# A change to a kernel

A Trainium2 kernel in Tile. Each change is traced through the code before it is run; then its result is given, and at the end why.

## The reference

~~~python
import jax, jax.numpy as jnp
from jax import lax
import numpy as np
D_MODEL = 1024
BATCH = 1
SEQ = 1024
DEPTH = 1
GRID_W = 64
CTX_LEN = 256
D_MIX = D_MODEL
D_ATTN = D_MIX // 2
D_CONV = D_MIX - D_ATTN
HEAD_DIM = 64
N_HEADS = D_ATTN // HEAD_DIM
WIN_H = 8
WIN_W = 16
CONV_K = 3
ROPE_THETA = 10000.0
RMS_EPS = 1e-6
SPLIT_POINTS = (D_ATTN, 2 * D_ATTN, 3 * D_ATTN, 4 * D_ATTN,
                4 * D_ATTN + D_CONV, 4 * D_ATTN + 2 * D_CONV, 4 * D_ATTN + 3 * D_CONV)
D_IN = 4 * D_ATTN + 4 * D_CONV
kernel_name = "hybrid_natten_shortconv_dit_block"
def rmsnorm(x, g):
    xf = x.astype(jnp.float32)
    y = xf * lax.rsqrt(jnp.mean(xf * xf, axis=-1, keepdims=True) + RMS_EPS)
    return (y * g.astype(jnp.float32)).astype(x.dtype)
def adaln(cond, w_ada, b_ada):
    m = jax.nn.silu(cond) @ w_ada + b_ada
    return jnp.split(m, 3, axis=-1)
def heads(t):
    return t.reshape(*t.shape[:-1], N_HEADS, HEAD_DIM)
def axial_rope(t, n_cols):
    S = t.shape[1]
    nf = HEAD_DIM // 4
    inv = ROPE_THETA ** (-jnp.arange(nf, dtype=jnp.float32) / nf)
    pos = jnp.arange(S, dtype=jnp.int32)
    row = (pos // n_cols).astype(jnp.float32)
    col = (pos % n_cols).astype(jnp.float32)
    ang = jnp.stack([row[:, None] * inv, col[:, None] * inv], axis=1)
    cos = jnp.cos(ang)[:, None, :, None, :]
    sin = jnp.sin(ang)[:, None, :, None, :]
    tf = t.astype(jnp.float32).reshape(*t.shape[:-1], 2, 2, nf)
    rot = jnp.stack([-tf[..., 1, :], tf[..., 0, :]], axis=-2)
    return (tf * cos + rot * sin).reshape(t.shape).astype(t.dtype)
def neighbourhood_attention(q, k, v, kc, vc, rpb):
    Bn, S, H, Dh = q.shape
    rows = S // GRID_W
    wh = min(WIN_H, rows)
    scale = Dh ** -0.5
    q_plain = q.reshape(Bn, rows, GRID_W, H, Dh)
    q_rot = axial_rope(q, GRID_W).reshape(Bn, rows, GRID_W, H, Dh)
    k_rot = axial_rope(k, GRID_W).reshape(Bn, rows, GRID_W, H, Dh)
    v_g = v.reshape(Bn, rows, GRID_W, H, Dh)
    qi = jnp.arange(rows)
    row_start = jnp.clip(qi - wh // 2, 0, rows - wh)
    row_idx = row_start[:, None] + jnp.arange(wh)[None, :]
    k_rows = k_rot[:, row_idx]
    v_rows = v_g[:, row_idx]
    cols = jnp.arange(GRID_W)
    col_start = jnp.clip(cols - WIN_W // 2, 0, GRID_W - WIN_W)
    col_valid = (cols[None, :] >= col_start[:, None]) & (cols[None, :] < col_start[:, None] + WIN_W)
    dr = row_idx - qi[:, None] + (WIN_H - 1)
    dc = jnp.clip(cols[None, :] - cols[:, None] + (WIN_W - 1), 0, 2 * WIN_W - 2)
    bias = rpb[:, dr[:, None, :, None], dc[None, :, None, :]].astype(jnp.float32)
    s_lat = jnp.einsum('biqhd,birkhd->bhiqrk', q_rot, k_rows,
                       preferred_element_type=jnp.float32) * scale + bias
    s_lat = jnp.where(col_valid[:, None, :], s_lat, -jnp.inf)
    s_ctx = jnp.einsum('biqhd,blhd->bhiql', q_plain, kc,
                       preferred_element_type=jnp.float32) * scale
    n_lat = wh * GRID_W
    s = jnp.concatenate([s_lat.reshape(*s_lat.shape[:4], n_lat), s_ctx], axis=-1)
    p = jax.nn.softmax(s, axis=-1).astype(v.dtype)
    p_lat = p[..., :n_lat].reshape(s_lat.shape)
    p_ctx = p[..., n_lat:]
    o = (jnp.einsum('bhiqrk,birkhd->biqhd', p_lat, v_rows)
         + jnp.einsum('bhiql,blhd->biqhd', p_ctx, vc))
    return o.reshape(Bn, S, H * Dh)
def context_attention(qc, kc, vc):
    Bn, L, H, Dh = qc.shape
    s = jnp.einsum('blhd,bmhd->bhlm', qc, kc, preferred_element_type=jnp.float32) * (Dh ** -0.5)
    p = jax.nn.softmax(s, axis=-1).astype(vc.dtype)
    return jnp.einsum('bhlm,bmhd->blhd', p, vc).reshape(Bn, L, H * Dh)
def centred_short_conv(u, w, b):
    L = u.shape[1]
    pad = CONV_K // 2
    up = jnp.pad(u, ((0, 0), (pad, pad), (0, 0)))
    y = b
    for i in range(CONV_K):
        y = y + up[:, i:i + L] * w[i]
    return y
def gated_short_conv(u, bg, cg, zc, conv_w, conv_b):
    return bg * centred_short_conv(cg * u, conv_w, conv_b) * jax.nn.silu(zc)
def hybrid_layer(x, ctx, c, c_ctx, w_ada, b_ada, norm_g, w_in, q_norm_g, k_norm_g,
                 rpb, conv_w, conv_b, w_out, update_ctx):
    shift, scale, gate = adaln(c, w_ada, b_ada)
    shift_c, scale_c, gate_c = adaln(c_ctx, w_ada, b_ada)
    h = rmsnorm(x, norm_g) * (1 + scale[:, None]) + shift[:, None]
    hc = rmsnorm(ctx, norm_g) * (1 + scale_c) + shift_c
    q, k, v, za, u, bg, cg, zc = jnp.split(h @ w_in, SPLIT_POINTS, axis=-1)
    q = rmsnorm(heads(q), q_norm_g)
    k = rmsnorm(heads(k), k_norm_g)
    if update_ctx:
        qc, kc, vc, zac, uc, bgc, cgc, zcc = jnp.split(hc @ w_in, SPLIT_POINTS, axis=-1)
    else:
        kc, vc = jnp.split(hc @ w_in[:, D_ATTN:3 * D_ATTN], 2, axis=-1)
    kc = rmsnorm(heads(kc), k_norm_g)
    vc = heads(vc)
    attn = neighbourhood_attention(q, k, heads(v), kc, vc, rpb) * jax.nn.silu(za)
    conv = gated_short_conv(u, bg, cg, zc, conv_w, conv_b)
    x_new = x + gate[:, None] * (jnp.concatenate([attn, conv], axis=-1) @ w_out)
    if update_ctx:
        qc = rmsnorm(heads(qc), q_norm_g)
        attn_c = context_attention(qc, kc, vc) * jax.nn.silu(zac)
        conv_c = gated_short_conv(uc, bgc, cgc, zcc, conv_w, conv_b)
        ctx_new = ctx + gate_c * (jnp.concatenate([attn_c, conv_c], axis=-1) @ w_out)
    else:
        ctx_new = ctx
    return x_new, ctx_new
def setup_inputs(seed: int = 0) -> dict:
    key = jax.random.key(seed)
    ks = jax.random.split(key, 14)
    f32 = jnp.float32
    x = jax.random.normal(ks[0], (BATCH, SEQ, D_MODEL), f32)
    c = jax.random.normal(ks[1], (BATCH, D_MODEL), f32)
    ctx = jax.random.normal(ks[2], (BATCH, CTX_LEN, D_MODEL), f32)
    c_ctx = jax.random.normal(ks[3], (D_MODEL,), f32)
    w_ada = jax.random.normal(ks[4], (DEPTH, D_MODEL, 3 * D_MODEL), f32) * (0.5 * D_MODEL ** -0.5)
    b_ada = jax.random.normal(ks[5], (DEPTH, 3 * D_MODEL), f32) * 0.01
    norm_g = 1.0 + 0.1 * jax.random.normal(ks[6], (DEPTH, D_MODEL), f32)
    w_in = jax.random.normal(ks[7], (DEPTH, D_MODEL, D_IN), f32) * D_MODEL ** -0.5
    q_norm_g = 1.0 + 0.1 * jax.random.normal(ks[8], (DEPTH, HEAD_DIM), f32)
    k_norm_g = 1.0 + 0.1 * jax.random.normal(ks[9], (DEPTH, HEAD_DIM), f32)
    rpb = 0.1 * jax.random.normal(ks[10], (DEPTH, N_HEADS, 2 * WIN_H - 1, 2 * WIN_W - 1), f32)
    conv_w = jax.random.normal(ks[11], (DEPTH, CONV_K, D_CONV), f32) * CONV_K ** -0.5
    conv_b = 0.01 * jax.random.normal(ks[12], (DEPTH, D_CONV), f32)
    w_out = jax.random.normal(ks[13], (DEPTH, D_MIX, D_MODEL), f32) * D_MIX ** -0.5
    return {"x": x, "c": c, "ctx": ctx, "c_ctx": c_ctx, "w_ada": w_ada, "b_ada": b_ada,
            "norm_g": norm_g, "w_in": w_in, "q_norm_g": q_norm_g, "k_norm_g": k_norm_g,
            "rpb": rpb, "conv_w": conv_w, "conv_b": conv_b, "w_out": w_out}
def reference(x, c, ctx, c_ctx, w_ada, b_ada, norm_g, w_in, q_norm_g, k_norm_g,
              rpb, conv_w, conv_b, w_out):
    for l in range(DEPTH):
        x, ctx = hybrid_layer(x, ctx, c, c_ctx, w_ada[l], b_ada[l], norm_g[l], w_in[l],
                              q_norm_g[l], k_norm_g[l], rpb[l], conv_w[l], conv_b[l], w_out[l],
                              update_ctx=(l < DEPTH - 1))
    return x
_drawn_inputs = setup_inputs
def setup_inputs(seed=0):
    import zlib
    import numpy as np
    out = dict(_drawn_inputs(seed))
    spreads = {}
    factors = {'ctx': 6.223,
     'b_ada': 7.052,
     'q_norm_g': 8.0,
     'k_norm_g': 8.0,
     'rpb': 50.423,
     'conv_b': 36.693}
    for name, (base, spread) in spreads.items():
        noise = np.random.default_rng([zlib.crc32(name.encode()), seed]).standard_normal(out[name].shape)
        drawn = base * np.exp(spread * noise) if base else spread * noise
        out[name] = __import__('jax').numpy.asarray(drawn.astype(out[name].dtype))
    for name, factor in factors.items():
        out[name] = (out[name] * factor).astype(out[name].dtype)
    return out
~~~

## The kernel

This version passes the check below. Parts that the changes do not touch are left out, as marked.

~~~python
from contextlib import ExitStack
import numpy as np
import concourse.bacc as bacc
import concourse.bass as bass
import concourse.tile as tile
from concourse import bass_isa, mybir
from concourse.bass_utils import run_bass_kernel_spmd
F32 = mybir.dt.float32
F32R = mybir.dt.float32r
BF16 = mybir.dt.bfloat16
AF = mybir.ActivationFunctionType
ALU = mybir.AluOpType
# ... lines 13 to 15 left out
P = 128
D = 1024
T = 1024
L = 256
KT = D // P
GW, GH = 64, 16
NB = 8
NH, HD = 8, 64
# ... lines 24 to 27 left out
def body(tc, es, x, c, ctxt, c_ctx, w_ada, b_ada, norm_g, w_in, q_g, k_g, rpbr, conv_w, conv_b,
         w_out, cst, out):
    nc = tc.nc
    pe, act, dve, pool, sp = nc.tensor, nc.scalar, nc.vector, nc.gpsimd, nc.sync
    def sbuf(name, side=None, bufs=1):
        kw = {} if side is None else {"side": side}
# ... lines 34 to 36 left out
    def mm3(ps, ah, al, bh, bl, first, last):
        pe.matmul(ps, ah, bh, start=first, stop=False)
        pe.matmul(ps, ah, bl, start=False, stop=False)
        pe.matmul(ps, al, bh, start=False, stop=last)
    dr = es.enter_context(tc.tile_pool(name="dr", bufs=1, space=DRAM))
    hc_d = dr.tile([KT, P, 2 * L], F32, name="hc_d")
    t2_d = dr.tile([8, NH * 31, 24], F32, name="t2_d")
    t3_d = dr.tile([NH, 16, 8, 384], F32, name="t3_d")
    o_d = dr.tile([NPAIR, P, T], F32, name="o_d")
    t_d = dr.tile([4, P, T], F32, name="t_d")
    z_d = dr.tile([KT, P, T], F32, name="z_d")
    g_d = dr.tile([1, D], F32, name="g_d")
    rs_d = dr.tile([NH, 2, 512], F32, name="rs_d")
    ri_d = dr.tile([NH, 2, 512], F32, name="ri_d")
    cp = es.enter_context(sbuf("cp"))
    cs = cp.tile([P, cst.shape[1] - P - 2], F32, name="cs")
    ci = cp.tile([P, P + 2], F32, name="ci")
    sp.dma_start(ci, cst[:, 0:P + 2])
    ident, comb = ci[:, 0:P], ci[0:4, P:P + 2]
    o = 0
    cos_t = cs[:, o:o + 512].rearrange("p (b d) -> p b d", b=NB); o += 512
    sin_t = cs[:, o:o + 512].rearrange("p (b d) -> p b d", b=NB); o += 512
# ... lines 59 to 61 left out
    rows = [(c[0], 8), (c_ctx, 8), (norm_g[0], 8), (b_ada[0, 0:2048], 16),
            (conv_w[0], 12), (conv_b[0], 4)]
    r = 0
    for src, n in rows:
        if len(src.shape) == 2:
            sp.dma_start(vec[r:r + n], src.rearrange("t (a p) -> (t a) p", p=P))
        else:
            sp.dma_start(vec[r:r + n], src.rearrange("(a p) -> a p", p=P))
# ... lines 70 to 82 left out
    hs = ExitStack()
    hpool = hs.enter_context(sbuf("hpool", side="right"))
    hh = [hpool.tile([P, T], F32R, name=f"hh{k}") for k in range(KT)]
    hl = [hpool.tile([P, T], F32R, name=f"hl{k}") for k in range(KT)]
    class Pair:
        pass
    def load_chunk(pp, col, k, bufs=8):
        raw = pp.tile([P, 3, P], F32, name="wr", tag="wr", bufs=2)
        sp.dma_start(raw, bass.AP(w_in.tensor, w_in.offset + (k * P) * 4096 + col,
                                  [[4096, P], [512, 3], [1, P]]))
        raw = raw[:].rearrange("p a b -> p (a b)")
        wh = pp.tile([P, 384], F32R, name="wh", tag="wh", bufs=bufs)
        wl = pp.tile([P, 384], F32R, name="wl", tag="wl", bufs=bufs)
        act.copy(wh, raw)
        dve.tensor_tensor(wl, raw, wh[:].bitcast(F32), ALU.subtract)
        return wh, wl
    def head_rms(pp, ps, qn, n):
        sq = pp.tile([P, 256], F32, name="sq", tag="sq", bufs=2)
        act.activation(sq[:, :n * HD], ps[:, :n * HD], AF.Square)
        ss = pp.tile([P, 4], F32, name="ss", tag="ss", bufs=3)
        dve.tensor_reduce(ss[:, :n], sq[:, :n * HD].rearrange("p (h d) -> p h d", d=HD), AX.X, ALU.add)
        pool.tensor_scalar(ss[:, :n], ss[:, :n], 1.0 / HD, EPS, ALU.mult, ALU.add)
        pool.tensor_tensor(ss[:, :n], ss[:, :n], mhalf[:, :n], ALU.pow)
        for h in range(n):
            dve.scalar_tensor_tensor(qn[:, h * HD:(h + 1) * HD], ps[:, h * HD:(h + 1) * HD],
                                     ss[:, h:h + 1], gqk[:, 1 if n == 2 else h // 2],
                                     ALU.mult, ALU.mult)
    def put_v(vh, vl, ps):
        src = ps.rearrange("p (s d) -> p s d", s=2)
        v2 = vh.rearrange("p (a d) -> p a d", d=HD)[:, 0:3:2]
        l2 = vl.rearrange("p (a d) -> p a d", d=HD)[:, 0:3:2]
        act.copy(v2, src)
        dve.tensor_tensor(l2, src, v2.bitcast(F32), ALU.subtract)
    def put_k(kt, kl, ps, at, n):
        a, b = slice(0, 64), slice(64, P)
        cols = slice(at, at + n)
        act.copy(kt[a, 0, cols], ps[a])
        act.copy(kt[b, 1, cols], ps[b])
        dve.tensor_tensor(kl[a, cols], ps[a], kt[a, 0, cols].bitcast(F32), ALU.subtract)
        dve.tensor_tensor(kl[b, cols], ps[b], kt[b, 1, cols].bitcast(F32), ALU.subtract)
# ... lines 123 to 132 stand in the diff
        dve.tensor_tensor(rot[:].rearrange("p (h d) -> p h d", h=4),
                          qn[:].rearrange("p (h d) -> p h d", h=4),
                          cos_t[:, t:t + 1].broadcast_to([P, 4, HD]), ALU.mult)
        for f in range(2):
            sn = sin_t[:, t].rearrange("p (o a f i) -> p o a f i", o=1, a=2, f=2)[:, :, :, f]
            pool.tensor_tensor(t4[:, :, :, f], q4[:, :, :, 1 - f],
                               sn.broadcast_to([P, 4, 2, 16]), ALU.mult)
        dve.tensor_tensor(rot, rot, tmp, ALU.add)
        return qn, rot
    def put_qk(psT, tag, pr, two, t0):
        pA = psT.tile([P, 2, 2, P], F32, name="trA", tag=tag, bufs=2)
        pB = psT.tile([P, 512], F32, name="trB", tag=tag, bufs=2)
        for i, (qn, rot) in enumerate(two):
            pe.transpose(pA[:, 0, i], rot[:, 0:P], ident)
            pe.transpose(pA[:, 1, i], qn[:, 0:P], ident)
            pe.transpose(pB[:, i * P:(i + 1) * P], rot[:, P:256], ident)
        a, b = slice(0, 64), slice(64, P)
        cols = slice(t0 * P, (t0 + 2) * P)
        src = pA[:].rearrange("p k i d -> p k (i d)")
        act.copy(pr.q[a, :, 0, cols], src[a])
        act.copy(pr.q[b, :, 1, cols], src[b])
        dve.tensor_tensor(pr.q[b, :, 0, cols], src[a], pr.q[a, :, 0, cols].bitcast(F32), ALU.subtract)
        dve.tensor_tensor(pr.q[a, :, 1, cols], src[b], pr.q[b, :, 1, cols].bitcast(F32), ALU.subtract)
        put_k(pr.k, pr.kl, pB[:, :256], t0 * P, 256)
    def ctx_part(pp, psT, pr, ch):
        acc = [psT.tile([P, 512], F32, name="cacc", tag="S", bufs=2) for _ in range(2)]
        for k in range(KT):
            hcs = pp.tile([P, 2, L], F32R, name="hcs", tag="hcs", bufs=3)
            sp.dma_start(hcs[:].bitcast(F32), hc_d[k].rearrange("p (a t) -> p a t", a=2))
            wh, wl = ch[k]
            for i in range(2):
                mm3(acc[i][:, :256], hcs[:, 0, i * P:(i + 1) * P], hcs[:, 1, i * P:(i + 1) * P],
# ... lines 165 to 171 stand in the diff
        put_k(pr.kc, pr.klc, pB[:, :256], 0, 256)
    def proj_tile(psT, ch, t, ks=range(KT), ps=None):
        if ps is None:
            ps = psT.tile([P, 512], F32, name="pacc", tag="SO"[t % 2], bufs=2)
        for k in ks:
            wh, wl = ch[k]
            mm3(ps[:, :384], hh[k][:, t * P:(t + 1) * P], hl[k][:, t * P:(t + 1) * P],
                wh, wl, k == 0, k == KT - 1)
        return ps
    def unit(col):
        raw = uw.tile([P, KT, P], F32, name="uraw", tag="uraw", bufs=1)
        sp.dma_start(raw, w_in[0, :, col:col + P].rearrange("(k p) n -> p k n", p=P))
        wh = uw.tile([P, KT, P], F32R, name="uh", tag="uh", bufs=2)
        wl = uw.tile([P, KT, P], F32R, name="ul", tag="ul", bufs=2)
        act.copy(wh, raw)
        dve.tensor_tensor(wl, raw, wh[:].bitcast(F32), ALU.subtract)
        for half in range(2):
            ps = psm.tile([P, 512], F32, name="pu", tag="U", bufs=2)
            cols = slice(half * 512, (half + 1) * 512)
            for k in range(KT):
                mm3(ps, wh[:, k], wl[:, k], hh[k][:, cols], hl[k][:, cols], k == 0, k == KT - 1)
            yield half, ps
    def blocked(v):
        return v.rearrange("p (b r c) -> p b r c", b=4, r=16)
    def natural(v, half):
        return v.rearrange("p (r b c) -> p b r c", r=16, b=8)[:, 4 * half:4 * half + 4]
    def z_col(f):
        return CZA + f * P if f < 4 else CZC + (f - 4) * P
    def spill_z(f):
        for half, ps in unit(z_col(f)):
            zb = cvp.tile([P, 512], F32, name="zb", tag="ub", bufs=2)
            act.copy(zb, ps)
            sp.dma_start(z_d[f, :, half * 512:(half + 1) * 512], zb)
    def conv_group(i, done=None):
        def halves_of(col):
            return enumerate(done[col]) if done else unit(col + i * P)
        cu = cvp.tile([P, T + 2], F32, name="cu", tag="cu", bufs=1)
        pool.memset(cu[:, 0:1], 0.0)
        pool.memset(cu[:, T + 1:T + 2], 0.0)
        ub = {}
        for half, ps in halves_of(CU):
            ub[half] = cvp.tile([P, 512], F32, name="ub", tag="ub", bufs=2)
            act.copy(ub[half], ps)
        for half, ps in halves_of(CCG):
            dve.tensor_tensor(natural(cu[:, 1:T + 1], half), blocked(ps), blocked(ub[half][:]), ALU.mult)
        cv = cvp.tile([P, T], F32, name="cv", tag="cv", bufs=1)
        pool.tensor_scalar(cv, cu[:, 1:T + 1], cw[:, 4 + i:5 + i], cb[:, i:i + 1], ALU.mult, ALU.add)
        dve.scalar_tensor_tensor(cv, cu[:, 0:T], cw[:, i:i + 1], cv, ALU.mult, ALU.add)
        dve.scalar_tensor_tensor(cv, cu[:, 2:T + 2], cw[:, 8 + i:9 + i], cv, ALU.mult, ALU.add)
        for half, ps in halves_of(CBG):
            tb = cvp.tile([P, 512], F32, name="tb", tag="ub", bufs=2)
            dve.tensor_tensor(blocked(tb[:]), blocked(ps), natural(cv[:], half), ALU.mult)
            sp.dma_start(t_d[i, :, half * 512:(half + 1) * 512], tb)
    uw = es.enter_context(sbuf("uw"))
    cvs = ExitStack()
    cvp = cvs.enter_context(sbuf("cvp"))
    xs = ExitStack()
# ... lines 229 to 231 left out
    xp = xs.enter_context(sbuf("xp", side="right"))
    pst = ExitStack()
    ps0 = pst.enter_context(psum("ps0"))
    pv = ps0.tile([P, 512], F32, name="pv", tag="tr", bufs=8)
    pe.transpose(pv[:, :nvec], vec[:nvec], ident[:nvec, :nvec])
    dve.tensor_copy(vecT, pv[:, :nvec])
    act.activation(c2[:].rearrange("p a k -> p (a k)"), vecT[:, 0:16], AF.Silu)
    dve.tensor_scalar(b1, bsc, 1.0, None, ALU.add)
    c4 = cp.tile([P, KT, 4], F32R, name="c4")
    c4h = c4[:, :, 0:2].rearrange("p k a -> p a k")
    act.copy(c4h, c2)
    dve.tensor_tensor(c4[:, :, 2:4].rearrange("p k a -> p a k"), c2, c4h.bitcast(F32), ALU.subtract)
    def load_slab(k):
        parts = []
        for j in range(2):
            s = sl.tile([P, KT, P], F32, name="slab", tag="slab", bufs=3)
            sp.dma_start(s, bass.AP(w_ada.tensor, w_ada.offset + j * 1024 + k * P,
                                    [[3072, P], [3072 * P, KT], [1, P]]))
            parts.append(s)
        return parts
    def slab_mm(k, parts):
        sh = sl.tile([P, KT, 2, P], F32R, name="slabh", tag="slabh", bufs=1)
        so = sl.tile([P, KT, 2, P], F32R, name="slabl", tag="slabl", bufs=1)
        pr_ = ps0.tile([P, 512], F32, name="pr", tag="tr", bufs=8)
        for j in range(2):
            act.copy(sh[:, :, j], parts[j])
            dve.tensor_tensor(so[:, :, j], parts[j], sh[:, :, j].bitcast(F32), ALU.subtract)
# ... lines 259 to 263 left out
        act.copy(rw, pr_[:4, :256])
        pm = ps0.tile([P, 512], F32, name="pm", tag="tr", bufs=8)
        for j in range(2):
            pe.matmul(pm[:, 2 * j:2 * j + 2], rw[:, j * P:(j + 1) * P], comb,
                      start=(j == 0), stop=(j == 1), skip_group_check=True)
        abk = ab[:, k].rearrange("p (w j) -> p j w", w=2)
        dve.tensor_scalar(abk[:, 0], pm[:, 0:2], bsh[:, k:k + 1], None, ALU.add)
        dve.tensor_scalar(abk[:, 1], pm[:, 2:4], b1[:, k:k + 1], ng[:, k:k + 1], ALU.add, ALU.mult)
    def rms(xtile, n_name):
        sqj = xp.tile([P, D], BF16, name="sqj", tag="sqj", bufs=1)
        ss = xp.tile([P, 1], F32, name="xss", tag="xss", bufs=4)
        act.activation(sqj, xtile, AF.Square, accum_out=ss)
        pool.tensor_scalar(ss, ss, 1.0 / D, EPS, ALU.mult, ALU.add)
        pool.tensor_tensor(ss, ss, mhalf[:, 0:1], ALU.pow)
        dve.tensor_scalar(xtile, xtile, ss, None, ALU.mult)
    slabs = {0: load_slab(0)}
    xT = [xt.tile([P, T], F32, name=f"xT{k}") for k in range(KT)]
    slab_mm(0, slabs[0])
    for g in range(4):
        two = []
        for i in range(2):
            t = 2 * g + i
            xx = xp.tile([P, D], F32, name="xx", tag="xx", bufs=4)
            sp.dma_start(xx, x[0, t * P:(t + 1) * P])
            rms(xx, t)
            two.append(xx)
        for k2 in range(KT // 2):
            pt = ps0.tile([P, 2, 256], F32, name="pt", tag="tr", bufs=8)
            for kk in range(2):
                for i in range(2):
                    k = 2 * k2 + kk
                    pe.transpose(pt[:, kk, i * P:(i + 1) * P], two[i][:, k * P:(k + 1) * P], ident)
            for kk in range(2):
                k = 2 * k2 + kk
                src = pt[:, kk].rearrange("p (r b c) -> p r b c", r=4, b=8)
                dst = xT[k][:].rearrange("p (b r c) -> p r b c", b=8, r=16)[:, 4 * g:4 * g + 4]
                if kk == 0:
                    act.copy(dst, src)
                else:
                    dve.tensor_copy(dst, src)
    sp.dma_start(cs, cst[:, P + 2:])
    gqk = cp.tile([P, 2, HD], F32, name="gqk")
    sp.dma_start(gqk[:, 0], q_g.broadcast_to([P, HD]))
    sp.dma_start(gqk[:, 1], k_g.broadcast_to([P, HD]))
    dve.tensor_scalar(gqk[:, 0], gqk[:, 0], 0.125, None, ALU.mult)
    acc0 = [[ps0.tile([P, 512], F32, name=f"acc{u}{i}", tag="tr", bufs=8) for i in range(2)] for u in range(3)]
    xcs = []
    for k in range(KT):
        if k + 1 < KT:
            slabs[k + 1] = load_slab(k + 1)
        wh, wl = load_chunk(pp0, CU, k, 3)
        dve.tensor_scalar(xT[k], xT[k], ab[:, k, 1:2], ab[:, k, 0:1], ALU.mult, ALU.add)
        act.copy(hh[k], xT[k])
        dve.tensor_tensor(hl[k], xT[k], hh[k][:].bitcast(F32), ALU.subtract)
        if k + 1 < KT:
            slab_mm(k + 1, slabs[k + 1])
        for u in range(3):
            for half in range(2):
                uc, cols = slice(u * P, (u + 1) * P), slice(half * 512, (half + 1) * 512)
                mm3(acc0[u][half], wh[:, uc], wl[:, uc], hh[k][:, cols], hl[k][:, cols], k == 0, k == KT - 1)
    for i in range(2):
        xx = xp.tile([P, D], F32, name="xx", tag="xx", bufs=4)
        sp.dma_start(xx, ctxt[0, i * P:(i + 1) * P])
        rms(xx, 8 + i)
        xcs.append(xx)
    for k2 in range(KT // 2):
        pt = ps0.tile([P, 2, 256], F32, name="pt", tag="tr", bufs=8)
        for kk in range(2):
            k = 2 * k2 + kk
            for i in range(2):
                pe.transpose(pt[:, kk, i * P:(i + 1) * P], xcs[i][:, k * P:(k + 1) * P], ident)
        for kk in range(2):
            k = 2 * k2 + kk
            hcw = xp.tile([P, L], F32, name="hcw", tag="hcw", bufs=2)
            hcs = xp.tile([P, 2, L], F32, name="hco", tag="hco", bufs=2)
            hch = xp.tile([P, L], F32R, name="hch", tag="hch", bufs=2)
            act.activation(hcw, pt[:, kk], AF.Identity, bias=ab[:, k, 2:3], scale=ab[:, k, 3:4])
            act.copy(hch, hcw)
            hcl = xp.tile([P, L], F32R, name="hcl", tag="hcl", bufs=2)
            dve.tensor_tensor(hcl, hcw, hch[:].bitcast(F32), ALU.subtract)
            sp.dma_start(hc_d[k, :, 0:L], hch[:].bitcast(F32))
            sp.dma_start(hc_d[k, :, L:2 * L], hcl[:].bitcast(F32))
    conv_group(0, {u: acc0[n] for n, u in enumerate((CU, CBG, CCG))})
    xs.close()
    pst.close()
    psm = es.enter_context(psum("psm"))
    prs = ExitStack()
    prp = prs.enter_context(sbuf("prp", side="right"))
    pr = Pair()
    pr.q = prp.tile([P, 2, 2, T], F32R, name="q_s")
    pr.k = prp.tile([P, 2, T], F32R, name="k_s")
    pr.kl = prp.tile([P, T], F32R, name="k_l")
    pr.vh = prp.tile([P, NB, 192], F32R, name="v_h")
    pr.vl = prp.tile([P, NB, 192], F32R, name="v_l")
    pr.kc = prp.tile([P, 2, L], F32R, name="kc_s")
    pr.klc = prp.tile([P, L], F32R, name="kc_l")
    pr.vch = prp.tile([P, 2, 192], F32R, name="vc_h")
    pr.vcl = prp.tile([P, 2, 192], F32R, name="vc_l")
    for v, val in ((pr.vh, 1.0), (pr.vl, 0.0), (pr.vch, 1.0), (pr.vcl, 0.0)):
        pool.memset(v[:, :, 64:128].bitcast(F32), val)
    for kc in range(8):
        sp.dma_start(t2_d[kc], bass.AP(rpbr.tensor, rpbr.offset + 7 - kc, [[31, NH * 31], [1, 24]]))
    t2 = t2_d[:]
    for kr in range(16):
# ... lines 368 to 502 stand in the diff
    def gate_part():
        gacc = cvp.tile([P, D], F32, name="gacc", tag="cv", bufs=1)
        pool.memset(gacc, 0.0)
        sp.dma_start(gacc[0:1], b_ada[0:1, 2 * D:3 * D])
        for q in range(8):
            gs = uw.tile([P, KT, P], F32, name="gs", tag="uraw", bufs=1)
            sp.dma_start(gs, bass.AP(w_ada.tensor, w_ada.offset + 2 * D + q * P,
                                     [[3072, P], [3072 * P, KT], [1, P]]))
            ga = gacc[:, q * P:(q + 1) * P]
            for kt in range(KT):
                dve.scalar_tensor_tensor(ga, gs[:, kt], c2[:, 0, kt:kt + 1], ga, ALU.mult, ALU.add)
        for nh in range(2):
            ps = psm.tile([P, 512], F32, name="pgate", tag="U", bufs=2)
            pe.matmul(ps, ones, gacc[:, nh * 512:(nh + 1) * 512], start=True, stop=True)
            gr = cvp.tile([P, 512], F32, name="gr", tag="ub", bufs=2)
            act.copy(gr[0:1], ps[0:1])
            sp.dma_start(g_d[:, nh * 512:(nh + 1) * 512], gr[0:1])
    direct = (1, 2, 3)
    for i in range(4):
        if i:
            conv_group(i)
        spill_z(4 + i)
    gate_part()
    spill_z(0)
    cvs.close()
    op = es.enter_context(sbuf("op"))
    yh = [op.tile([P, T], F32R, name=f"yh{f}") for f in range(KT)]
    yl = [op.tile([P, T], F32R, name=f"yl{f}") for f in range(KT)]
    def load_wo(wp, nh, f):
        raw = op.tile([P, 512], F32, name="woraw", tag="woraw", bufs=2)
        sp.dma_start(raw, w_out[0, f * P:(f + 1) * P, nh * 512:(nh + 1) * 512])
        wh = wp.tile([P, 512], F32R, name=f"woh{f}")
        wl = wp.tile([P, 512], F32R, name=f"wol{f}")
        act.copy(wh, raw)
        dve.tensor_tensor(wl, raw, wh[:].bitcast(F32), ALU.subtract)
        return wh, wl
    gate = op.tile([P, D], F32, name="gate")
    sp.dma_start(gate, g_d.broadcast_to([P, D]))
    forder = [4, 5, 6, 7, 0, 1, 2, 3]
    def gated(f, half, z):
        cols = slice(half * 512, (half + 1) * 512)
        zs = op.tile([P, 512], F32, name="zs", tag="zs", bufs=2)
        tb = op.tile([P, 512], F32, name="zt", tag="zt", bufs=2)
        sp.dma_start(tb, (o_d[f] if f < 4 else t_d[f - 4])[:, cols])
        if z is None:
            sp.dma_start(zs, z_d[f, :, cols])
            z = zs
        act.activation(zs, z, AF.Silu)
        dve.tensor_tensor(tb, tb, zs, ALU.mult)
        act.copy(natural(yh[f][:], half), blocked(tb[:]))
        dve.tensor_tensor(natural(yl[f][:], half), blocked(tb[:]),
                          natural(yh[f][:].bitcast(F32), half), ALU.subtract)
# ... lines 555 to 561 left out
    wp0 = es.enter_context(sbuf("wp0"))
    wo = [{f: load_wo(wp0, 0, f) for f in forder}]
    hs.close()
    wp1 = es.enter_context(sbuf("wp1", side="right"))
    wo.append({f: load_wo(wp1, 1, f) for f in forder})
    for nh in range(2):
        cols = slice(nh * 512, (nh + 1) * 512)
        for t in range(NB):
            rows = slice(t * P, (t + 1) * P)
            ps = psm.tile([P, 512], F32, name="pout", tag="U", bufs=2)
            for f in forder:
                mm3(ps, yh[f][:, rows], yl[f][:, rows], *wo[nh][f], f == forder[0], f == forder[-1])
            xr = op.tile([P, 512], F32, name="xr", tag="zt", bufs=2)
            sp.dma_start(xr, x[0, rows, cols])
            ot = op.tile([P, 512], F32, name="ot", tag="zs", bufs=2)
            dve.tensor_tensor(ot, ps, gate[:, cols], ALU.mult)
            pool.tensor_tensor(ot, ot, xr, ALU.add)
            sp.dma_start(out[0, rows, cols], ot)
def constants():
    p = np.arange(P)
    nf = HD // 4
    inv = np.power(10000.0, -np.arange(nf, dtype=np.float64) / nf).astype(np.float32)
    row = (p // 8).astype(np.float32)[:, None, None] + np.zeros((1, NB, 1), np.float32)
    col = (p % 8).astype(np.float32)[:, None, None] + 8.0 * np.arange(NB, dtype=np.float32)[None, :, None]
    ang = np.stack([row * inv, col * inv], axis=2).astype(np.float32)
    cos, sin = (f(ang.astype(np.float64)).astype(np.float32) for f in (np.cos, np.sin))
    cos = np.stack([cos, cos], axis=3)
    sin = np.stack([-sin, sin], axis=3)
    kr, kc = (p // 8)[:, None, None], (p % 8)[:, None, None]
    qr, q = np.arange(16)[None, :, None], (np.arange(24) - 8)[None, None, :]
    start = np.clip(qr - 4, 0, GH - 8)
    rowok = (kr >= start) & (kr < start + 8)
    colok = (kc - q >= -8) & (kc - q < 8)
    m_int = np.where(rowok & colok, np.float32(0), np.float32(NEG))
    m_row = np.where(rowok, np.float32(0), np.float32(NEG))[:, :, 0]
    comb = np.eye(2)[p % 2]
    parts = [np.eye(P), comb, cos, sin, m_int, m_row]
    return np.concatenate([a.reshape(P, -1).astype(np.float32) for a in parts], axis=1)
_INS = ["x", "c", "ctx", "c_ctx", "w_ada", "b_ada", "norm_g", "w_in", "q_norm_g", "k_norm_g", "rpb",
        "conv_w", "conv_b", "w_out"]
def kernel(**inputs):
    nc = bacc.Bacc("TRN2", target_bir_lowering=False, num_devices=1)
    arrays = {n: np.ascontiguousarray(inputs[n]) for n in _INS}
    rpb = arrays["rpb"][0]
    padded = np.zeros((NH, 31, 31), rpb.dtype)
    padded[:, 8:23] = rpb[:, ::-1, ::-1]
    arrays["rpb"] = padded
    arrays["cst"] = constants()
# ... lines 610 to 616 stand in the diff
~~~

## The check

Each version is built for the chip and then run in the instruction-level simulator with its race detector on. The run must end, and the outputs must be finite and agree with the reference within bounds. A version can fail by a data race, a semaphore race, a deadlock, NaN or inf, wrong values, a read of memory that it has not written, or a refusal by the build. The simulator fills memory that was never written with NaN and refuses most reads of bytes that still belong to an earlier tile. Tile gives a tile its slot at its first write; tiles of one tag take their slots in the order in which the code first writes them, while other ready work may be reordered; a deadlock over slots is found when the kernel is built.

## Change 1, to the kernel above

~~~diff
--- before.py
+++ after.py
@@ -123,10 +123,10 @@
         act.copy(kt[b, 0, cols], ps[a])
         act.copy(kt[a, 1, cols], ps[b])
     def evict_tile(pp, pr, ps, t):
-        qn = pp.tile([P, 256], F32, name="qn", tag="qn", bufs=3)
+        qn = pp.tile([P, 256], F32, name="qn", tag="qn", bufs=4)
         head_rms(pp, ps, qn, 4)
         put_v(pr.vh[:, t], pr.vl[:, t], ps[:, 256:384])
-        rot = pp.tile([P, 256], F32, name="rot", tag="rot", bufs=3)
+        rot = pp.tile([P, 256], F32, name="rot", tag="rot", bufs=4)
         tmp = pp.tile([P, 256], F32, name="rtmp", tag="rtmp", bufs=2)
         q4 = qn[:].rearrange("p (h a f i) -> p h a f i", h=4, a=2, f=2)
         t4 = tmp[:].rearrange("p (h a f i) -> p h a f i", h=4, a=2, f=2)
@@ -165,7 +165,7 @@
                     wh[:, P:384], wl[:, P:384], k == 0, k == KT - 1)
         pB = psT.tile([P, 512], F32, name="trC", tag="C", bufs=2)
         for i in range(2):
-            qn = pp.tile([P, 256], F32, name="qn", tag="qn", bufs=3)
+            qn = pp.tile([P, 256], F32, name="qn", tag="qn", bufs=4)
             head_rms(pp, acc[i], qn, 2)
             put_v(pr.vch[:, i], pr.vcl[:, i], acc[i][:, P:256])
             pe.transpose(pB[:, i * P:(i + 1) * P], qn[:, 0:P], ident)
@@ -368,135 +368,172 @@
         sp.dma_start(t3_d[:, kr], bass.AP(t2.tensor, t2.offset + (15 - kr) * 24,
                                           [[744, NH], [NH * 744, 8], [1, 384]]))
     def attention(ap, p):
-        for s in range(2):
-            h = 2 * p + s
-            rows = slice(64 * s, 64 * s + 64)
-            vcol = slice(64 * s, 64 * s + P)
+        mx = ap.tile([P, T], F32, name="mx")
+        mg = ap.tile([P, T], F32, name="mg")
+        late = []
+        steps = [(hd, g) for hd in (head(ap, p, s, mx, mg, late) for s in range(2)) for g in range(4)]
+        for n in range(len(steps) + 1):
+            if n < len(steps):
+                hd, g = steps[n]
+                hd.scores_of(g)
+            if n:
+                hd, g = steps[n - 1]
+                hd.out_of(g)
+            for f in [f for at, f in late if at <= n]:
+                f()
+            late[:] = [(at, f) for at, f in late if at > n]
+            for k, (at, f) in enumerate(late):
+                if at < 0:
+                    late[k] = (n + 2, f)
+        for at, f in late:
+            f()
+    class head:
+        def __init__(self, ap, p, s, mx, mg, late):
+            self.ap, self.p, self.s, self.mx, self.mg, self.late = ap, p, s, mx, mg, late
+            self.h = 2 * p + s
+            self.begun = False
+        def begin(self):
+            ap, h = self.ap, self.h
+            self.begun = True
+            self.rows = slice(64 * self.s, 64 * self.s + 64)
+            self.vcol = slice(64 * self.s, 64 * self.s + P)
             bm = ap.tile([P, 16, 24], F32, name="bm", tag="bm", bufs=2)
-            be = ap.tile([P, 2, 16, 8], F32, name="be", tag="be", bufs=2)
+            be = ap.tile([P, 2, 16, 8], F32, name="be", tag="be", bufs=1)
             bf = bm[:].rearrange("p a b -> p (a b)")
             sp.dma_start(bf, t3_d[h].rearrange("a b c -> (a b) c"))
             mr = m_row.rearrange("p (a o) -> p a o", o=1).broadcast_to([P, 16, 8])
             pool.tensor_tensor(be[:, 0], bm[:, :, 0:8], mr, ALU.add)
             pool.tensor_tensor(be[:, 1], bm[:, :, 16:24], mr, ALU.add)
             pool.tensor_tensor(bf, bf, m_int, ALU.add)
-            bmv = bm[:].rearrange("p r (o c) -> p o r c", o=3)
-            mx = ap.tile([P, T], F32, name="mx", tag="mx", bufs=2)
-            mg = ap.tile([P, T], F32, name="mg", tag="mg", bufs=1)
-            po = [psm.tile([P, 512], F32, name="po", tag="O", bufs=2) for _ in range(2)]
-            begun = [False, False]
-            sbt, cps = {}, {}
-            def ctx_scores(g):
-                pc = psm.tile([P, 2, 256], F32, name="pc", tag="C", bufs=2)
-                q = pr.q[:, 1, s, g * 256:(g + 1) * 256]
-                for i in range(2):
-                    pe.matmul(pc[:, i], pr.kc[:, s, i * P:(i + 1) * P], q,
-                              start=(i == 0), stop=False, skip_group_check=True)
-                    pe.matmul(pc[:, i], pr.klc[rows, i * P:(i + 1) * P], q[rows],
-                              start=False, stop=(i == 1), skip_group_check=True)
-                sc = ap.tile([P, 2, 256], F32, name="sc", tag="sc", bufs=3)
-                act.copy(sc, pc)
-                dve.tensor_tensor(mx[:, g * 256:(g + 1) * 256], pc[:, 0], sc[:, 1], ALU.max)
-                cps[g] = sc
-            def scores(j):
-                lo, hi = max(j - 1, 0), min(j + 1, NB - 1)
-                n = (hi - lo + 1) * P
-                ps = psm.tile([P, 512], F32, name="pss", tag="S", bufs=2)
-                q = pr.q[:, 0, s, lo * P:(hi + 1) * P]
-                pe.matmul(ps[:, :n], pr.k[:, s, j * P:(j + 1) * P], q, start=True, stop=False)
-                pe.matmul(ps[:, :n], pr.kl[rows, j * P:(j + 1) * P], q[rows], start=False, stop=True)
-                sb = ap.tile([P, 384], F32, name="sb", tag="sb", bufs=5)
-                pv = ps[:, :n].rearrange("p (o r c) -> p o r c", r=16, c=8)
-                sv = sb[:, :n].rearrange("p (o r c) -> p o r c", r=16, c=8)
-                o0 = lo - j + 1
-                parts = [(0, hi - lo + 1, bmv[:, o0:o0 + hi - lo + 1])]
-                if j == 1:
-                    parts = [(0, 1, be[:, 0:1]), (1, 3, bmv[:, 1:3])]
-                if j == NB - 2:
-                    parts = [(0, 2, bmv[:, 0:2]), (2, 3, be[:, 1:2])]
-                for a, b, bias in parts:
-                    dve.tensor_tensor(sv[:, a:b], pv[:, a:b], bias, ALU.add)
-                m = mx[:, lo * P:(hi + 1) * P]
-                dve.tensor_tensor(m, m, sb[:, :n], ALU.max)
-                sbt[j] = (sb, lo, hi, n)
-            def halves(shape, tag, bufs):
-                ph = ap.tile(shape, F32R, name="ph" + tag, tag="ph" + tag, bufs=bufs)
-                pl = ap.tile(shape, F32R, name="pl" + tag, tag="pl" + tag, bufs=bufs)
-                return ph, pl
-            def pv(bank, cols, vh, vl, ph, pl, last):
-                o_ = po[bank][:, cols]
-                pe.matmul(o_, vh, ph, start=not begun[bank], stop=False, skip_group_check=True)
-                pe.matmul(o_, vh, pl, start=False, stop=False, skip_group_check=True)
-                pe.matmul(o_, vl, ph, start=False, stop=last, skip_group_check=True)
-                begun[bank] = True
-            def lat_out(j):
-                sb, lo, hi, n = sbt.pop(j)
-                w = sb[:, :n]
-                dve.tensor_tensor(w, w, mg[:, lo * P:(hi + 1) * P], ALU.subtract)
-                act.activation(w, w, AF.Exp)
-                ph, pl = halves([P, 384], "l", 4)
-                act.copy(ph[:, :n], w)
-                dve.tensor_tensor(pl[:, :n], w, ph[:, :n].bitcast(F32), ALU.subtract)
-                for a, b in ((lo, min(hi, 3)), (max(lo, 4), hi)):
-                    if a <= b:
-                        src = slice((a - lo) * P, (b + 1 - lo) * P)
-                        pv(a // 4, slice((a % 4) * P, (b % 4 + 1) * P), pr.vh[:, j, vcol],
-                           pr.vl[:, j, vcol], ph[:, src], pl[:, src], (a // 4, j) in ((0, 4), (1, 7)))
-            def ctx_out(g):
-                sc = cps.pop(g)
-                m = mg[:, g * 256:(g + 1) * 256].rearrange("p (o q) -> p o q", o=1)
-                dve.tensor_tensor(sc, sc, m.broadcast_to([P, 2, 256]), ALU.subtract)
-                act.activation(sc, sc, AF.Exp)
-                ph, pl = halves([P, 2, 256], "c", 2)
-                act.copy(ph, sc)
-                pool.tensor_tensor(pl, sc, ph[:].bitcast(F32), ALU.subtract)
-                for i in range(2):
-                    pv(g // 2, slice((g % 2) * 256, (g % 2 + 1) * 256), pr.vch[:, i, vcol],
-                       pr.vcl[:, i, vcol], ph[:, i], pl[:, i], False)
-            def finish(bank):
-                cols = slice(bank * 512, (bank + 1) * 512)
-                r0 = 64 - 64 * s
-                ob = ap.tile([P, 512], F32, name="ob", tag="ob", bufs=2)
-                rb = ap.tile([P, 512], F32, name="rb", tag="rb", bufs=1)
-                act.copy(ob, po[bank])
-                sp.dma_start(rs_d[h, bank:bank + 1], ob[r0:r0 + 1])
-                ri = ap.tile([P, 4], F32, name="ri", tag="ri", bufs=2)
-                sp.dma_start(ri, rs_d[h, bank].rearrange("(p c) -> p c", c=4))
+            self.be, self.bmv = be, bm[:].rearrange("p r (o c) -> p o r c", o=3)
+            self.po = [psm.tile([P, 512], F32, name="po", tag="O", bufs=2) for _ in range(2)]
+            self.bank = [False, False]
+            self.sbt, self.cps = {}, {}
+        def scores_of(self, g):
+            if not self.begun:
+                self.begin()
+            for j in ((0, 1, 2), (3, 4), (5, 6), (7,))[g]:
+                if j == 0:
+                    self.ctx_scores(0)
+                if j % 2 and j + 1 < NB:
+                    self.ctx_scores((j + 1) // 2)
+                self.scores(j)
+            cols = slice(g * 256, (g + 1) * 256)
+            pool.partition_all_reduce(self.mg[:, cols], self.mx[:, cols], P, bass_isa.ReduceOp.max)
+        def out_of(self, g):
+            for j in ((0,), (1, 2), (3, 4), (5, 6, 7))[g]:
+                self.lat_sub(j)
+            self.ctx_out(g)
+            for j in ((0,), (1, 2), (3, 4), (5, 6, 7))[g]:
+                self.lat_out(j)
+            if g == 2:
+                self.finish(0)
+            if g == 3:
+                self.finish(1)
+        def ctx_scores(self, g):
+            ap, s, rows, mx = self.ap, self.s, self.rows, self.mx
+            pc = psm.tile([P, 2, 256], F32, name="pc", tag="C", bufs=2)
+            q = pr.q[:, 1, s, g * 256:(g + 1) * 256]
+            for i in range(2):
+                pe.matmul(pc[:, i], pr.kc[:, s, i * P:(i + 1) * P], q,
+                          start=(i == 0), stop=False, skip_group_check=True)
+                pe.matmul(pc[:, i], pr.klc[rows, i * P:(i + 1) * P], q[rows],
+                          start=False, stop=(i == 1), skip_group_check=True)
+            sc = ap.tile([P, 2, 256], F32, name="sc", tag="sc", bufs=4)
+            act.copy(sc, pc)
+            dve.tensor_tensor(mx[:, g * 256:(g + 1) * 256], pc[:, 0], sc[:, 1], ALU.max)
+            self.cps[g] = sc
+        def scores(self, j):
+            ap, s, rows, mx, be, bmv = self.ap, self.s, self.rows, self.mx, self.be, self.bmv
+            lo, hi = max(j - 1, 0), min(j + 1, NB - 1)
+            n = (hi - lo + 1) * P
+            ps = psm.tile([P, 512], F32, name="pss", tag="S", bufs=2)
+            q = pr.q[:, 0, s, lo * P:(hi + 1) * P]
+            pe.matmul(ps[:, :n], pr.k[:, s, j * P:(j + 1) * P], q, start=True, stop=False)
+            pe.matmul(ps[:, :n], pr.kl[rows, j * P:(j + 1) * P], q[rows], start=False, stop=True)
+            sb = ap.tile([P, 384], F32, name="sb", tag="sb", bufs=8)
+            pv = ps[:, :n].rearrange("p (o r c) -> p o r c", r=16, c=8)
+            sv = sb[:, :n].rearrange("p (o r c) -> p o r c", r=16, c=8)
+            o0 = lo - j + 1
+            parts = [(0, hi - lo + 1, bmv[:, o0:o0 + hi - lo + 1])]
+            if j == 1:
+                parts = [(0, 1, be[:, 0:1]), (1, 3, bmv[:, 1:3])]
+            if j == NB - 2:
+                parts = [(0, 2, bmv[:, 0:2]), (2, 3, be[:, 1:2])]
+            for a, b, bias in parts:
+                dve.tensor_tensor(sv[:, a:b], pv[:, a:b], bias, ALU.add)
+            m = mx[:, lo * P:(hi + 1) * P]
+            dve.tensor_tensor(m, m, sb[:, :n], ALU.max)
+            self.sbt[j] = (sb, lo, hi, n)
+        def pv(self, bank, cols, vh, vl, ph, pl, last):
+            o_ = self.po[bank][:, cols]
+            pe.matmul(o_, vh, ph, start=not self.bank[bank], stop=False, skip_group_check=True)
+            pe.matmul(o_, vh, pl, start=False, stop=False, skip_group_check=True)
+            pe.matmul(o_, vl, ph, start=False, stop=last, skip_group_check=True)
+            self.bank[bank] = True
+        def lat_sub(self, j):
+            sb, lo, hi, n = self.sbt[j]
+            w = sb[:, :n]
+            dve.tensor_tensor(w, w, self.mg[:, lo * P:(hi + 1) * P], ALU.subtract)
+            act.activation(w, w, AF.Exp)
+        def lat_out(self, j):
+            ap, vcol = self.ap, self.vcol
+            sb, lo, hi, n = self.sbt.pop(j)
+            w = sb[:, :n]
+            ph = ap.tile([P, 384], F32R, name="phl", tag="phl", bufs=4)
+            pl = ap.tile([P, 384], F32R, name="pll", tag="pll", bufs=3)
+            act.copy(ph[:, :n], w)
+            dve.tensor_tensor(pl[:, :n], w, ph[:, :n].bitcast(F32), ALU.subtract)
+            for a, b in ((lo, min(hi, 3)), (max(lo, 4), hi)):
+                if a <= b:
+                    src = slice((a - lo) * P, (b + 1 - lo) * P)
+                    self.pv(a // 4, slice((a % 4) * P, (b % 4 + 1) * P), pr.vh[:, j, vcol],
+                            pr.vl[:, j, vcol], ph[:, src], pl[:, src], (a // 4, j) in ((0, 4), (1, 7)))
+        def ctx_out(self, g):
+            ap, vcol = self.ap, self.vcol
+            sc = self.cps.pop(g)
+            m = self.mg[:, g * 256:(g + 1) * 256].rearrange("p (o q) -> p o q", o=1)
+            dve.tensor_tensor(sc, sc, m.broadcast_to([P, 2, 256]), ALU.subtract)
+            act.activation(sc, sc, AF.Exp)
+            ph = ap.tile([P, 2, 256], F32R, name="phc", tag="phc", bufs=2)
+            pl = ap.tile([P, 2, 256], F32R, name="plc", tag="plc", bufs=2)
+            act.copy(ph, sc)
+            pool.tensor_tensor(pl, sc, ph[:].bitcast(F32), ALU.subtract)
+            for i in range(2):
+                self.pv(g // 2, slice((g % 2) * 256, (g % 2 + 1) * 256), pr.vch[:, i, vcol],
+                        pr.vcl[:, i, vcol], ph[:, i], pl[:, i], False)
+        def finish(self, bank):
+            ap, h, rows, p = self.ap, self.h, self.rows, self.p
+            cols = slice(bank * 512, (bank + 1) * 512)
+            r0 = 64 - 64 * self.s
+            ob = ap.tile([P, 512], F32, name="ob", tag="ob", bufs=2)
+            rb = ap.tile([P, 512], F32, name="rb", tag="rb", bufs=1)
+            act.copy(ob, self.po[bank])
+            sp.dma_start(rs_d[h, bank:bank + 1], ob[r0:r0 + 1])
+            ri = ap.tile([P, 4], F32, name="ri", tag="ri", bufs=2)
+            sp.dma_start(ri, rs_d[h, bank].rearrange("(p c) -> p c", c=4))
+            def norm():
                 dve.reciprocal(ri, ri)
                 sp.dma_start(ri_d[h, bank].rearrange("(p c) -> p c", c=4), ri)
                 sp.dma_start(rb[rows], ri_d[h, bank:bank + 1].broadcast_to([64, 512]))
-                dve.tensor_tensor(ob[rows], ob[rows], rb[rows], ALU.mult)
+                self.late.append((-1, scale))
+            def scale():
+                pool.tensor_tensor(ob[rows], ob[rows], rb[rows], ALU.mult)
                 sp.dma_start(o_d[p, rows, cols], ob[rows])
-            ctx_scores(0)
-            for j in range(NB):
-                if j % 2 and j + 1 < NB:
-                    ctx_scores((j + 1) // 2)
-                scores(j)
-                g = {2: 0, 4: 1, 6: 2, 7: 3}.get(j)
-                if g is None:
-                    continue
-                cols = slice(g * 256, (g + 1) * 256)
-                pool.partition_all_reduce(mg[:, cols], mx[:, cols], P, bass_isa.ReduceOp.max)
-                for jj in {0: (0,), 1: (1, 2), 2: (3, 4), 3: (5, 6, 7)}[g]:
-                    if jj == 5:
-                        ctx_out(3)
-                    lat_out(jj)
-                if g < 3:
-                    ctx_out(g)
-                if g == 2:
-                    finish(0)
-                if g == 3:
-                    finish(1)
+            self.late.append((-1, norm))
     for p in range(NPAIR):
         with sbuf("ppn") as pp:
             ch = [load_chunk(pp, CQ + p * P, k) for k in range(KT)]
-            two = []
-            for t in range(NB):
-                two.append(evict_tile(pp, pr, proj_tile(psm, ch, t), t))
-                if t % 2:
-                    put_qk(psm, "C", pr, two, t - 1)
-                    two = []
             ctx_part(pp, psm, pr, ch)
+            ev = {}
+            for t in range(NB + 1):
+                if t < NB:
+                    ps = proj_tile(psm, ch, t)
+                if t % 2 == 1 and t >= 3 or t == NB:
+                    t0 = t - 3 if t < NB else t - 2
+                    put_qk(psm, "C", pr, [ev.pop(t0), ev.pop(t0 + 1)], t0)
+                if t < NB:
+                    ev[t] = evict_tile(pp, pr, ps, t)
         with sbuf("att") as ap:
             attention(ap, p)
     prs.close()
@@ -610,7 +647,7 @@
     aps = [nc.dram_tensor(f"in_{n}", a.shape, mybir.dt.from_np(a.dtype), kind="ExternalInput").ap()
            for n, a in arrays.items()]
     out = nc.dram_tensor("out", (1, T, D), F32, kind="ExternalOutput").ap()
-    with tile.TileContext(nc) as tc, ExitStack() as es:
+    with tile.TileContext(nc, schedule_with_timeline_sim=True) as tc, ExitStack() as es:
         body(tc, es, *aps, out)
     r = run_bass_kernel_spmd(nc, [{f"in_{n}": a for n, a in arrays.items()}], core_ids=[0])
     return r.results[0]["out"]
~~~

### Trace

1. The diff, hunk by hunk.
- `evict_tile`: tags `qn` and `rot` go from 3 to 4 slots of 1 KiB per partition.
- `ctx_part`: its `qn` also takes `bufs=4`.
- `attention`: rewritten as eight `(head, g)` steps with the output stage one step behind. `mx` and `mg` become one tile each, shared by both heads. `be` goes 2 to 1, `sc` 3 to 4, `sb` 5 to 8 and `pll` 4 to 3. PSUM tags S, C and O keep two banks each. The tail of `finish` moves into `norm` and `scale`, queued on the list `late`. The final multiply moves from the Vector engine to GpSimd.
- Pair loop: `ctx_part` now runs before the projections, and `put_qk` trails by a tile.
- `TileContext` gains `schedule_with_timeline_sim=True`.

2. Slots of `qn` and `rot`. At t=3, `ev` holds tiles 0, 1 and 2; `put_qk` reads 0 and 1, then `evict_tile` writes 3. At t=5 it takes 2 and 3, at t=7 4 and 5, and at t=8 `t0 = t - 2` = 6 takes 6 and 7. Every pair 0, 2, 4, 6 is consumed and at most three are live before a write, under four slots. The two context `qn` tiles are transposed inside `ctx_part`, before this loop. `cacc` (tag S) is read by `head_rms` and `put_v` in `ctx_part`, so both S banks come free for `pacc`.

3. Space in `att`. `mx` and `mg` go from 12 KiB to 8 (-4). `sb` adds 3 x 1.5 = 4.5, `sc` adds 2, `be` drops 1 and `pll` drops 1.5. The sum is 0, so the attention pool does not grow. `ppn` grows by 2 KiB; its printed tags come to about 46 KiB, below the roughly 57 KiB of `att`, which opens at the same place after `ppn` closes.

4. Are the maxima complete when reduced? At g=0, `ctx_scores(0)` fills `mx[0:256]` and scores(0) updates 0:256. At j=1, `ctx_scores(1)` fills 256:512 before scores(1) updates 0:384, and scores(2) updates 128:512. Blocks 0 and 1 get contributions from j=0..2 only, all in. At g=1, j=3 first fills 512:768, then updates 256:640; j=4 updates 384:768, so blocks 2 and 3 are complete. At g=2, j=5 and 6 complete blocks 4 and 5. At g=3, j=7 completes the rest.

5. Does sharing `mx` and `mg` mix the heads? At n=4, head 1 overwrites `mx[0:512]`, after head 0's last reduction at n=3, and writes `mg[0:256]`. Head 0's `out_of(3)` then reads `mg` at 512:896 (j=5), 640:1024, 768:1024 and 768:1024 for the context. These are disjoint. At n=5 head 1 writes `mg[256:512]` and reads 0:256 of its own. The lagging stage always finds its own head's maxima, and Tile orders the overlapping accesses to each tile.

6. Slot counts in the pipeline. `sb` live: n=1 gives j=0..4 (five), n=2 gives 1..6 (six), n=3 gives 3..7 (five), n=4 gives 5, 6, 7 plus head 1's 0, 1, 2 (six), under eight. `sc` live is at most three, under four. `be` of head 0 is last read at j=6 (n=2) and rewritten at n=4. Head 1's `po` is only named at n=4; its first write is in `out_of(0)` at n=5, after `act.copy(ob, self.po[bank])` for both banks at n=3 and n=4. `phl` and `pll` are consumed per `lat_out`. No slot cycle appears.

7. New names. `head` is bound in `body` before `attention` is called, and the methods reach `psm`, `pr` and `pe` as closures. `pv` inside `scores` is a local; the method is called as `self.pv`. `self.bank` is the begun list and `self.po[bank]` is indexed by the argument. All resolve.

8. Who runs `norm` and `scale`? `finish` ends with `self.late.append((-1, norm))`. `self.late` is the same list as `late` in `attention`, since only `late[:]` is assigned. At n=3, head 0's `out_of(2)` calls `finish(0)`, so `late` is `[(-1, norm)]`. Next comes `for f in [f for at, f in late if at <= n]: f()`. The stamp is -1 and n is 3, so -1 <= 3 holds and `norm` runs at once rather than after the loop that would stamp it n + 2. The restamping loop stands after the filter.

9. What `norm` leaves behind. It takes the reciprocal, stores `ri_d`, loads `rb[rows]`, and executes `self.late.append((-1, scale))`. The inner list had already been built, so `scale` is not in this pass. `late` is now `[(-1, norm), (-1, scale)]`. Then `late[:] = [(at, f) for at, f in late if at > n]` tests -1 > 3 for both: false. Both entries go, and `scale` has never been called. The restamping loop sees an empty list.

10. The other calls. `finish(1)` of head 0 is at n=4, `finish(0)` of head 1 at n=7 and `finish(1)` at n=8. Each time the queue goes norm, append scale, drop both. The final `for at, f in late: f()` after n=8 finds nothing. Can an entry ever reach `late[k] = (n + 2, f)`? Only one with `at < 0` that survived `at > n`, with n >= 0: none can. So `scale` is called zero times in all pairs.

11. Consequence. The only printed write of `o_d` is `sp.dma_start(o_d[p, rows, cols], ob[rows])` in `scale`. The old code issued it unconditionally in `finish`. The reader is `sp.dma_start(tb, (o_d[f] if f < 4 else t_d[f - 4])[:, cols])` in `gated`. The calls of `gated` lie in left-out lines, but the output product uses `yh[f]` for all of `forder`, including 0..3, and `gated` is what fills them. The DRAM tile `o_d` is thus read with no byte written.

12. Remaining places. The GpSimd multiply in `scale` would have had SBUF operands only; it is never traced. `rb` with one slot is written by `norm` and freed. The reduction and `pool.tensor_tensor(pl, ...)` touch SBUF only. `act.copy(sc, pc)` and the `ALU.max` both read bank `pc` as before; Tile serializes two engines on one bank. What the scheduling flag changes is not shown.

13. Weighing. The lost `scale` is decided in Python tracing, so it holds on every schedule: attention output never reaches `o_d`, and `gated` reads it. The forecast is a read of never-written memory, caught either as the unwritten tile or at the load. Should that read be let through, what it brings is the NaN fill, so NaN is the second choice.

Verdict before the run: it reads memory that it has not written, or goes out of bounds (chance of passing: 2 in 100).

### Result

The version produced NaN or inf.

~~~text
NonfiniteError: o_d_60 has 65536 nan elements, 100%
~~~

## Trying a fix

Steps 8 to 11 found it: unstamped `scale` entries are discarded, so `o_d` is never stored. The message's 65536 elements are one [128, 512] load of `o_d` in `gated`, all NaN. The queue must keep negative stamps, and each `scale` must precede the next `norm`.

~~~diff
--- before.py
+++ after.py
@@ -380,12 +380,12 @@
                 hd, g = steps[n - 1]
                 hd.out_of(g)
-            for f in [f for at, f in late if at <= n]:
+            for f in [f for at, f in late if 0 <= at <= n]:
                 f()
-            late[:] = [(at, f) for at, f in late if at > n]
+            late[:] = [(at, f) for at, f in late if at < 0 or at > n]
             for k, (at, f) in enumerate(late):
                 if at < 0:
-                    late[k] = (n + 2, f)
-        for at, f in late:
-            f()
+                    late[k] = (n + 1, f)
+        while late:
+            late.pop(0)[1]()
     class head:
         def __init__(self, ap, p, s, mx, mg, late):
@@ -517,5 +517,5 @@
                 sp.dma_start(ri_d[h, bank].rearrange("(p c) -> p c", c=4), ri)
                 sp.dma_start(rb[rows], ri_d[h, bank:bank + 1].broadcast_to([64, 512]))
-                self.late.append((-1, scale))
+                self.late.insert(0, (-1, scale))
             def scale():
                 pool.tensor_tensor(ob[rows], ob[rows], rb[rows], ALU.mult)
~~~

Head 0 runs `norm` at n=4 and 5 and `scale` at 5 and 6; head 1 runs its first `norm` at 8, and the closing loop drains the rest. Each `scale` is traced before the next `norm` writes the one `rb` slot, and both precede the third `ob` at n=7. No tile grows. The remaining risk is what the scheduling flag does, or a fault hidden behind the missing stores. Chance of passing: 85 in 100.

The patched version passed the check.

The patched version passed, which confirms that keeping and draining the entries cures the fault; it was not run on a chip. The patch gives up one step of each entry's lag, `n + 2` becoming `n + 1`. That 65536 elements "are one [128, 512] load" is likely, since the calls of `gated` are left out. "must precede the next `norm`" is too strong: the first `scale` needs only its own tiles, and other ready work may be reordered.

## Why change 1 failed

A closure that is never called issues no instruction; this comes from the code, and the NaN fill is the simulator's. Before the change, `finish` issued the multiply and the store of `ob[rows]` itself, so no queue stood between the attention result and DRAM. A chip would be harmed too: the stores are absent from the program, so whatever DRAM held would enter the output (not run).

The trace in hindsight. The cause was reached; the form put first was a refused read of unwritten memory, and the NaN fill that the message reports was the second choice of step 13. Steps 8 to 10 decided it. Recounted, the finishes do fall at n = 3, 4, 7 and 8. Step 11 rested on left-out lines for the calls of `gated`; the NaN in `o_d` bears out that the tile is read. The build completing also bears out step 6, which found no slot cycle in this version; the patched version, where `scale` is traced, built as well.

To carry over. When work is moved into deferred callbacks, run the queue by hand at the first step that fills it, and check that an entry survives the filter before it is restamped and that one appended during the drain is not lost.
